# Filler transposes on the tensor engine around the index matmuls and before the last expert step

A Trainium2 kernel in raw Bass, reviewed for correctness before it was run.

## The reference

~~~python
import math
import jax, jax.numpy as jnp
from jax import lax
import numpy as np
D_MODEL = 1024
BATCH = 1
SEQ = 256
DEPTH = 1
DEC_BATCH = 8
DEC_SEQ = 8
PAST_LEN = 1024
PAGE_SIZE = 128
HEAD_DIM = 64
N_FOX_HEADS = 8
N_MOBA_HEADS = 8
FOX_WIDTH = N_FOX_HEADS * HEAD_DIM
MOBA_WIDTH = N_MOBA_HEADS * HEAD_DIM
IN_WIDTH = 3 * FOX_WIDTH + N_FOX_HEADS + 3 * MOBA_WIDTH
FOX_QBLOCK = 128
MOBA_BLOCK = 256
MOBA_TOPK = 3
MOBA_QCHUNK = 16
T5_BUCKETS = 32
T5_MAX_DIST = 128
N_GROUPS = 4
EXPERTS_PER_GROUP = 8
N_EXPERTS = N_GROUPS * EXPERTS_PER_GROUP
TOPK_IN_GROUP = 2
D_EXPERT = D_MODEL // 4
MOE_ROW_BLOCK = 128
RMS_EPS = 1e-6
kernel_name = 'hymba_fox_moba_hmoe_decode_step'
def rmsnorm(x, g):
    xf = x.astype(jnp.float32)
    y = xf * lax.rsqrt(jnp.mean(xf * xf, axis=-1, keepdims=True) + RMS_EPS)
    return (y * g.astype(jnp.float32)).astype(x.dtype)
def ada_modulation(c, w_ada, b_ada):
    m = jnp.einsum('bd,de->be', jax.nn.silu(c), w_ada) + b_ada
    return jnp.split(m[:, None, :], 6, axis=-1)
def modulate(h, shift, scale):
    return h * (1.0 + scale) + shift
def masked_softmax(s, mask):
    return jax.nn.softmax(jnp.where(mask, s.astype(jnp.float32), -jnp.inf), axis=-1)
def t5_bucket(rel):
    max_exact = T5_BUCKETS // 2
    rel = jnp.maximum(rel, 0)
    relf = jnp.maximum(rel, 1).astype(jnp.float32)
    large = max_exact + (jnp.log(relf / max_exact) / math.log(T5_MAX_DIST / max_exact)
                         * (T5_BUCKETS - max_exact)).astype(jnp.int32)
    large = jnp.minimum(large, T5_BUCKETS - 1)
    return jnp.where(rel < max_exact, rel, large)
def project(h, w_in, b_forget):
    B, S, _ = h.shape
    z = jnp.einsum('bsd,de->bse', h, w_in)
    widths = [FOX_WIDTH] * 3 + [N_FOX_HEADS] + [MOBA_WIDTH] * 3
    cuts = [int(c) for c in np.cumsum(widths)[:-1]]
    fq, fk, fv, fg, mq, mk, mv = jnp.split(z, cuts, axis=-1)
    logf = jax.nn.log_sigmoid(fg.astype(jnp.float32) + b_forget.astype(jnp.float32))
    hf = lambda t: t.reshape(B, S, N_FOX_HEADS, HEAD_DIM)
    hm = lambda t: t.reshape(B, S, N_MOBA_HEADS, HEAD_DIM)
    return hf(fq), hf(fk), hf(fv), logf, hm(mq), hm(mk), hm(mv)
def fox_attend(q, k, v, fq, fk, q_pos, k_pos):
    s = jnp.einsum('bqhd,bthd->bhqt', q, k).astype(jnp.float32) * HEAD_DIM ** -0.5
    s = s + fq[..., :, None] - fk[..., None, :]
    p = masked_softmax(s, k_pos[None, :] <= q_pos[:, None])
    return jnp.einsum('bhqt,bthd->bqhd', p.astype(v.dtype), v)
def fox_prompt(q, k, v, logf):
    B, S, H, Dh = q.shape
    F = jnp.cumsum(logf, axis=1).transpose(0, 2, 1)
    pos = jnp.arange(S, dtype=jnp.int32)
    nqb = S // FOX_QBLOCK
    q_blk = q.reshape(B, nqb, FOX_QBLOCK, H, Dh).transpose(1, 0, 2, 3, 4)
    f_blk = F.reshape(B, H, nqb, FOX_QBLOCK).transpose(2, 0, 1, 3)
    p_blk = pos.reshape(nqb, FOX_QBLOCK)
    out = lax.map(lambda a: fox_attend(a[0], k, v, a[1], F, a[2], pos), (q_blk, f_blk, p_blk))
    return out.transpose(1, 0, 2, 3, 4).reshape(B, S, H * Dh)
def fox_sample(q, k, v, logf, cache_k, cache_v, cache_logf, page_table):
    DB, DS, H, Dh = q.shape
    past_k = cache_k[page_table].reshape(DB, -1, H, Dh)
    past_v = cache_v[page_table].reshape(DB, -1, H, Dh)
    past_l = cache_logf[page_table].reshape(DB, -1, H)
    past_len = past_k.shape[1]
    k_all = jnp.concatenate([past_k, k], axis=1)
    v_all = jnp.concatenate([past_v, v], axis=1)
    F = jnp.cumsum(jnp.concatenate([past_l.astype(jnp.float32), logf], axis=1), axis=1).transpose(0, 2, 1)
    k_pos = jnp.arange(past_len + DS, dtype=jnp.int32)
    q_pos = k_pos[past_len:]
    out = fox_attend(q, k_all, v_all, F[..., past_len:], F, q_pos, k_pos)
    return out.reshape(DB, DS, H * Dh)
def pad_to_blocks(t, n_blocks):
    pad = n_blocks * MOBA_BLOCK - t.shape[1]
    return jnp.pad(t, ((0, 0), (0, pad), (0, 0), (0, 0)))
def block_means(k_pad):
    B, T, H, Dh = k_pad.shape
    kb = k_pad.reshape(B, T // MOBA_BLOCK, MOBA_BLOCK, H, Dh).astype(jnp.float32)
    return kb.mean(axis=2).astype(k_pad.dtype)
def moba_attend(q, q_pos, k_pad, v_pad, k_mean, t5_bias):
    B, Q, H, Dh = q.shape
    NB = k_mean.shape[1]
    n_sel = min(MOBA_TOPK, NB)
    own = (q_pos // MOBA_BLOCK).astype(jnp.int32)
    gate = jnp.einsum('bqhd,bnhd->bhqn', q, k_mean).astype(jnp.float32)
    gate = jnp.where(jnp.arange(NB)[None, :] < own[:, None], gate, -jnp.inf)
    _, sel = lax.top_k(gate, n_sel)
    sel_ok = jnp.arange(n_sel)[None, :] < own[:, None]
    blk = jnp.concatenate([sel.astype(jnp.int32),
                           jnp.broadcast_to(own[:, None], (B, H, Q, 1))], axis=-1)
    blk_ok = jnp.concatenate([jnp.broadcast_to(sel_ok, (B, H, Q, n_sel)),
                              jnp.ones((B, H, Q, 1), dtype=bool)], axis=-1)
    ns = blk.shape[-1]
    kb = k_pad.reshape(B, NB, MOBA_BLOCK, H, Dh)
    vb = v_pad.reshape(B, NB, MOBA_BLOCK, H, Dh)
    bi = jnp.arange(B)[:, None, None, None]
    hi = jnp.arange(H)[None, :, None, None]
    kg = kb[bi, blk, :, hi]
    vg = vb[bi, blk, :, hi]
    key_pos = blk[..., None] * MOBA_BLOCK + jnp.arange(MOBA_BLOCK, dtype=jnp.int32)
    rel = q_pos[:, None, None] - key_pos
    mask = blk_ok[..., None] & (rel >= 0)
    bias = t5_bias.T[hi[..., None], t5_bucket(rel)].astype(jnp.float32)
    s = jnp.einsum('bqhd,bhqnkd->bhqnk', q, kg).astype(jnp.float32) * HEAD_DIM ** -0.5 + bias
    p = masked_softmax(s.reshape(B, H, Q, ns * MOBA_BLOCK), mask.reshape(B, H, Q, ns * MOBA_BLOCK))
    return jnp.einsum('bhqm,bhqmd->bqhd', p.astype(vg.dtype),
                      vg.reshape(B, H, Q, ns * MOBA_BLOCK, Dh))
def moba_prompt(q, k, v, t5_bias):
    B, S, H, Dh = q.shape
    nb = -(-S // MOBA_BLOCK)
    k_pad = pad_to_blocks(k, nb)
    v_pad = pad_to_blocks(v, nb)
    k_mean = block_means(k_pad)
    nqc = S // MOBA_QCHUNK
    q_c = q.reshape(B, nqc, MOBA_QCHUNK, H, Dh).transpose(1, 0, 2, 3, 4)
    p_c = jnp.arange(S, dtype=jnp.int32).reshape(nqc, MOBA_QCHUNK)
    out = lax.map(lambda a: moba_attend(a[0], a[1], k_pad, v_pad, k_mean, t5_bias), (q_c, p_c))
    return out.transpose(1, 0, 2, 3, 4).reshape(B, S, H * Dh)
def moba_sample(q, k, v, cache_k, cache_v, page_table, t5_bias):
    DB, DS, H, Dh = q.shape
    past_k = cache_k[page_table].reshape(DB, -1, H, Dh)
    past_v = cache_v[page_table].reshape(DB, -1, H, Dh)
    past_len = past_k.shape[1]
    nb = -(-(past_len + DS) // MOBA_BLOCK)
    k_pad = pad_to_blocks(jnp.concatenate([past_k, k], axis=1), nb)
    v_pad = pad_to_blocks(jnp.concatenate([past_v, v], axis=1), nb)
    q_pos = past_len + jnp.arange(DS, dtype=jnp.int32)
    out = moba_attend(q, q_pos, k_pad, v_pad, block_means(k_pad), t5_bias)
    return out.reshape(DB, DS, H * Dh)
def merge_groups(o_fox, o_moba, g_fox, g_moba, w_out):
    o = jnp.concatenate([rmsnorm(o_fox, g_fox), rmsnorm(o_moba, g_moba)], axis=-1)
    return jnp.einsum('bse,ed->bsd', o, w_out)
def grouped_expert_mlp(h, expert_id, weight, w1, w3, w2):
    N, D = h.shape
    A = N * TOPK_IN_GROUP
    flat_e = expert_id.reshape(A).astype(jnp.int32)
    flat_tok = jnp.arange(A, dtype=jnp.int32) // TOPK_IN_GROUP
    flat_w = weight.reshape(A)
    order = jnp.argsort(flat_e)
    e_sorted = flat_e[order]
    tok_sorted = flat_tok[order]
    counts = jnp.bincount(flat_e, length=N_EXPERTS)
    start = jnp.cumsum(counts) - counts
    padded = (counts + MOE_ROW_BLOCK - 1) // MOE_ROW_BLOCK * MOE_ROW_BLOCK
    pend = jnp.cumsum(padded)
    pstart = pend - padded
    dest = pstart[e_sorted] + (jnp.arange(A, dtype=jnp.int32) - start[e_sorted])
    n_blocks = -(-(A + N_EXPERTS * (MOE_ROW_BLOCK - 1)) // MOE_ROW_BLOCK)
    rows = jnp.zeros((n_blocks * MOE_ROW_BLOCK, D), h.dtype).at[dest].set(h[tok_sorted])
    block_e = jnp.clip(jnp.searchsorted(pend, jnp.arange(n_blocks) * MOE_ROW_BLOCK, side='right'),
                       0, N_EXPERTS - 1)
    def block_mlp(a):
        xb, e = a
        return (jax.nn.silu(xb @ w1[e]) * (xb @ w3[e])) @ w2[e]
    y = lax.map(block_mlp, (rows.reshape(n_blocks, MOE_ROW_BLOCK, D), block_e)).reshape(-1, D)
    contrib = y[dest] * flat_w[order][:, None].astype(y.dtype)
    return jnp.zeros((N, D), y.dtype).at[tok_sorted].add(contrib)
def hier_moe(h, w_rg, b_rg, w_re, b_re, w1, w3, w2):
    N = h.shape[0]
    hf = h.astype(jnp.float32)
    g_logits = jnp.einsum('nd,dg->ng', hf, w_rg.astype(jnp.float32)) + b_rg.astype(jnp.float32)
    g_prob = jax.nn.softmax(g_logits, axis=-1)
    g_idx = jnp.argmax(g_logits, axis=-1)
    g_w = jnp.take_along_axis(g_prob, g_idx[:, None], axis=-1)
    e_logits = (jnp.einsum('nd,de->ne', hf, w_re.astype(jnp.float32)) + b_re.astype(jnp.float32))
    e_logits = jnp.take_along_axis(e_logits.reshape(N, N_GROUPS, EXPERTS_PER_GROUP),
                                   g_idx[:, None, None], axis=1)[:, 0]
    top_p, top_i = lax.top_k(jax.nn.softmax(e_logits, axis=-1), TOPK_IN_GROUP)
    top_p = top_p / jnp.sum(top_p, axis=-1, keepdims=True)
    expert_id = g_idx[:, None].astype(jnp.int32) * EXPERTS_PER_GROUP + top_i
    return grouped_expert_mlp(h, expert_id, g_w * top_p, w1, w3, w2)
def ffn_sublayer(x, shift, scale, gate, g, w_rg, b_rg, w_re, b_re, w1, w3, w2):
    B, S, D = x.shape
    h = modulate(rmsnorm(x, g), shift, scale)
    y = hier_moe(h.reshape(B * S, D), w_rg, b_rg, w_re, b_re, w1, w3, w2).reshape(B, S, D)
    return x + gate * y
def setup_inputs(seed: int = 0) -> dict:
    key = jax.random.key(seed)
    ks = jax.random.split(key, 32)
    D = D_MODEL
    n_pages = PAST_LEN // PAGE_SIZE
    n_used = DEC_BATCH * n_pages
    n_phys = (5 * n_used + 3) // 4
    nrm = lambda k, shape, s=1.0: s * jax.random.normal(k, shape, jnp.float32)
    page_table = jax.random.permutation(ks[7], n_phys)[:n_used].reshape(DEC_BATCH, n_pages).astype(jnp.int32)
    b_forget = jnp.broadcast_to(jnp.linspace(1.0, 5.0, N_FOX_HEADS), (DEPTH, N_FOX_HEADS)) \
        + nrm(ks[14], (DEPTH, N_FOX_HEADS), 0.1)
    return {
        'x_prompt': nrm(ks[0], (BATCH, SEQ, D)),
        'x_sample': nrm(ks[1], (DEC_BATCH, DEC_SEQ, D)),
        'cache_fox_k': nrm(ks[2], (DEPTH, n_phys, PAGE_SIZE, N_FOX_HEADS, HEAD_DIM)),
        'cache_fox_v': nrm(ks[3], (DEPTH, n_phys, PAGE_SIZE, N_FOX_HEADS, HEAD_DIM)),
        'cache_fox_logf': jax.nn.log_sigmoid(3.0 + nrm(ks[4], (DEPTH, n_phys, PAGE_SIZE, N_FOX_HEADS))),
        'cache_moba_k': nrm(ks[5], (DEPTH, n_phys, PAGE_SIZE, N_MOBA_HEADS, HEAD_DIM)),
        'cache_moba_v': nrm(ks[6], (DEPTH, n_phys, PAGE_SIZE, N_MOBA_HEADS, HEAD_DIM)),
        'page_table': page_table,
        'c_prompt': nrm(ks[8], (BATCH, D)),
        'c_sample': nrm(ks[9], (DEC_BATCH, D)),
        'w_ada': nrm(ks[10], (DEPTH, D, 6 * D), 0.5 * D ** -0.5),
        'b_ada': nrm(ks[11], (DEPTH, 6 * D), 0.02),
        'g_attn': 1.0 + nrm(ks[12], (DEPTH, D), 0.02),
        'w_in': nrm(ks[13], (DEPTH, D, IN_WIDTH), D ** -0.5),
        'b_forget': b_forget,
        'g_out_fox': 1.0 + nrm(ks[15], (DEPTH, FOX_WIDTH), 0.02),
        'g_out_moba': 1.0 + nrm(ks[16], (DEPTH, MOBA_WIDTH), 0.02),
        't5_bias': nrm(ks[17], (T5_BUCKETS, N_MOBA_HEADS), 0.3),
        'w_out': nrm(ks[18], (DEPTH, D, D), D ** -0.5),
        'g_ffn': 1.0 + nrm(ks[19], (DEPTH, D), 0.02),
        'w_router_group': nrm(ks[20], (DEPTH, D, N_GROUPS), D ** -0.5),
        'b_router_group': nrm(ks[21], (DEPTH, N_GROUPS), 0.01),
        'w_router_expert': nrm(ks[22], (DEPTH, D, N_EXPERTS), D ** -0.5),
        'b_router_expert': nrm(ks[23], (DEPTH, N_EXPERTS), 0.01),
        'w1': nrm(ks[24], (DEPTH, N_EXPERTS, D, D_EXPERT), D ** -0.5),
        'w3': nrm(ks[25], (DEPTH, N_EXPERTS, D, D_EXPERT), D ** -0.5),
        'w2': nrm(ks[26], (DEPTH, N_EXPERTS, D_EXPERT, D), D_EXPERT ** -0.5),
        'g_final': 1.0 + nrm(ks[27], (D,), 0.02),
    }
def reference(x_prompt, x_sample, cache_fox_k, cache_fox_v, cache_fox_logf, cache_moba_k, cache_moba_v,
              page_table, c_prompt, c_sample, w_ada, b_ada, g_attn, w_in, b_forget, g_out_fox, g_out_moba,
              t5_bias, w_out, g_ffn, w_router_group, b_router_group, w_router_expert, b_router_expert,
              w1, w3, w2, g_final):
    xp, xs = x_prompt, x_sample
    p_fk, p_fv, p_fl, p_mk, p_mv = [], [], [], [], []
    s_fk, s_fv, s_fl, s_mk, s_mv = [], [], [], [], []
    for l in range(DEPTH):
        mp = ada_modulation(c_prompt, w_ada[l], b_ada[l])
        ms = ada_modulation(c_sample, w_ada[l], b_ada[l])
        hp = modulate(rmsnorm(xp, g_attn[l]), mp[0], mp[1])
        fq, fk, fv, fl, mq, mk, mv = project(hp, w_in[l], b_forget[l])
        o = merge_groups(fox_prompt(fq, fk, fv, fl), moba_prompt(mq, mk, mv, t5_bias),
                         g_out_fox[l], g_out_moba[l], w_out[l])
        xp = xp + mp[2] * o
        p_fk.append(fk); p_fv.append(fv); p_fl.append(fl); p_mk.append(mk); p_mv.append(mv)
        hs = modulate(rmsnorm(xs, g_attn[l]), ms[0], ms[1])
        fq, fk, fv, fl, mq, mk, mv = project(hs, w_in[l], b_forget[l])
        o_fox = fox_sample(fq, fk, fv, fl, cache_fox_k[l], cache_fox_v[l], cache_fox_logf[l], page_table)
        o_moba = moba_sample(mq, mk, mv, cache_moba_k[l], cache_moba_v[l], page_table, t5_bias)
        xs = xs + ms[2] * merge_groups(o_fox, o_moba, g_out_fox[l], g_out_moba[l], w_out[l])
        s_fk.append(fk); s_fv.append(fv); s_fl.append(fl); s_mk.append(mk); s_mv.append(mv)
        xp = ffn_sublayer(xp, mp[3], mp[4], mp[5], g_ffn[l], w_router_group[l], b_router_group[l],
                          w_router_expert[l], b_router_expert[l], w1[l], w3[l], w2[l])
        xs = ffn_sublayer(xs, ms[3], ms[4], ms[5], g_ffn[l], w_router_group[l], b_router_group[l],
                          w_router_expert[l], b_router_expert[l], w1[l], w3[l], w2[l])
    y_prompt = rmsnorm(xp, g_final)
    y_sample = rmsnorm(xs, g_final)
    new_fox_k_prompt = jnp.stack(p_fk)
    new_fox_v_prompt = jnp.stack(p_fv)
    new_fox_logf_prompt = jnp.stack(p_fl)
    new_moba_k_prompt = jnp.stack(p_mk)
    new_moba_v_prompt = jnp.stack(p_mv)
    new_fox_k_sample = jnp.stack(s_fk)
    new_fox_v_sample = jnp.stack(s_fv)
    new_fox_logf_sample = jnp.stack(s_fl)
    new_moba_k_sample = jnp.stack(s_mk)
    new_moba_v_sample = jnp.stack(s_mv)
    return (y_prompt, y_sample, new_fox_k_prompt, new_fox_v_prompt, new_fox_logf_prompt,
            new_moba_k_prompt, new_moba_v_prompt, new_fox_k_sample, new_fox_v_sample,
            new_fox_logf_sample, new_moba_k_sample, new_moba_v_sample)
_drawn_inputs = setup_inputs
def setup_inputs(seed=0):
    import zlib
    import numpy as np
    out = dict(_drawn_inputs(seed))
    spreads = {}
    factors = {'g_attn': 2.99,
     'g_out_fox': 8.0,
     'g_out_moba': 8.0,
     'g_ffn': 4.374,
     'b_router_group': 8.0,
     'b_router_expert': 6.949,
     'g_final': 3.087}
    for name, (base, spread) in spreads.items():
        noise = np.random.default_rng([zlib.crc32(name.encode()), seed]).standard_normal(out[name].shape)
        drawn = base * np.exp(spread * noise) if base else spread * noise
        out[name] = __import__('jax').numpy.asarray(drawn.astype(out[name].dtype))
    for name, factor in factors.items():
        out[name] = (out[name] * factor).astype(out[name].dtype)
    return out
~~~

## The kernel before

This version passed the check below.

Parts that the change does not touch are left out, as marked.

~~~python
from contextlib import ExitStack
import numpy as np
import concourse.bass as bass
from concourse import mybir
F32 = mybir.dt.float32
I32 = mybir.dt.int32
U32 = mybir.dt.uint32
ALU = mybir.AluOpType
ACT = mybir.ActivationFunctionType
AX = mybir.AxisListType
P = 128
D = 1024
KC = D // P
NP = 256
NB = 8
NQ = 8
NS = NB * NQ
NT = NP + NS
TILES = [(0, P), (P, P), (2 * P, NS)]
H = 8
HD = 64
W = H * HD
PC = W // P
PAGES = 8
PAGE = 128
NSEQ = NB + 1
NEG = -1.0e30
EPS = 1e-6
NG, EPG = 4, 8
NE = NG * EPG
DE = 256
FC = DE // P
BLK = 64
ASSIGN = 2 * NT
SORTED = ASSIGN + BLK
MAXOV = (ASSIGN - 1) // BLK
BUCKETS = 32
MOD_SHIFT1, MOD_SCALE1, MOD_GATE1, MOD_SHIFT2, MOD_SCALE2, MOD_GATE2 = range(6)
CONST = {}
_at = 0
for _n, _w in [("ident", P), ("ones", P), ("pick", P), ("pick_own", P), ("causal", 2 * P), ("before", P),
# ... lines 42 to 44 left out
    if _n == "suf_lo":
        NCONST = _at
    CONST[_n] = (_at, _at + _w)
    _at += _w
NEARLY = CONST["back_no"][0] - NCONST
NLATE = P
REV = 256
FWD = 144
WROW = 384 + NQ + FWD
WREP = 32
def make_constants():
    c = np.zeros((P, NCONST + NEARLY + NLATE), np.float32)
    k, m = np.arange(P)[:, None], np.arange(P)[None, :]
    def put(name, v):
        a, b = CONST[name]
        c[:, a:b] = v
    put("ident", k == m)
    put("ones", 1.0)
    put("suf_lo", (k // 32 == m // 32) & (k > m))
# ... lines 64 to 96 left out
def trunk_kernel(nc, ins, outs):
# ... lines 98 to 103 left out
    scr_f = nc.dram_tensor("scr_f", (H, NP), F32).ap()
    scr_w = nc.dram_tensor("scr_w", (H, WREP, WROW), F32).ap()
    scr_h = nc.dram_tensor("scr_h", (NT, D), F32).ap()
    scr_g = nc.dram_tensor("scr_g", (NSEQ, D), F32).ap()
    scr_y = nc.dram_tensor("scr_y", (ASSIGN + MAXOV * BLK, D), F32).ap()
    y_halves = scr_y[0:ASSIGN, :].rearrange("r (h n) -> (r h) n", h=2)
    with ExitStack() as ctx:
        def sb(name, shape, dt=F32):
            return ctx.enter_context(nc.sbuf_tensor(name, shape, dt))
        def sem(name):
            return ctx.enter_context(nc.semaphore(name))
        RS = 3
        SLOT = 8 * D
        ES = 4
        ESLOT = 2 * KC * DE + FC * D
# ... lines 119 to 138 left out
        def const(name, rows=P):
            a, b = CONST[name]
            return cst[0:rows, a:b] if a < NCONST else early[0:rows, a - NCONST:b - NCONST]
        ident, ones = const("ident"), const("ones")
        modT = sb("modT", [P, 6 * KC, NSEQ])
        parT = sb("parT", [P, 72])
# ... lines 145 to 236 left out
        NJ = ASSIGN // P
# ... lines 238 to 245 left out
        A = region(3072, 192).rearrange("p (a t n) -> p a t n", a=2, t=3)
# ... lines 247 to 279 left out
        ps = [ctx.enter_context(nc.psum_tensor(f"ps{i}", [P, 512], F32)) for i in range(8)]
# ... lines 281 to 301 left out
        S = {n: sem(n) for n in names}
        rows_in = [(k_in[0], 32 * NB), (k_in[1], 32 * NB), (v_in[0], 32 * NB), (v_in[1], 32 * NB), (head_in, 64)]
        block = ctx.enter_context(nc.Block())
        HELD = ES + 2
        LOAD_TURNS = (NE - HELD) // HELD
        TURNS = LOAD_TURNS - 1
        FIRST = HELD + 1
        LAST = FIRST + TURNS * HELD
# ... lines 310 to 315 left out
        PROJ = ([(True, 2, j * P, j) for j in range(8)]
                + [(False, 3, 0, (0, t)) for t in range(3)] + [(True, 3, W + j * P, 8 + j) for j in range(4)]
                + [(True, 4, j * P, 12 + j) for j in range(4)] + [(False, 4, W, (1, t)) for t in range(3)])
        SAMPLE_VALUES = (10, 21)
        FIN_TILES = (2, 0, 1)
# ... lines 321 to 330 left out
        TOK_ROUNDS = ([(0, t, hf) for t in range(2) for hf in range(2)]
# ... lines 332 to 336 left out
        ADA_SLOT = [1, 2, 0, 0, 0, 1]
        ADA_FREE = [1, 1, 2, 3, 4, 3]
        ADA_IN = [2, 1, 2, 3, 4, 5]
        WIN_SLOT = {2: 0, 3: 1, 4: 2}
        WIN_IN = {2: 1, 3: 4, 4: 2}
# ... lines 342 to 345 left out
        OUT_ROUNDS = ([(m, 0, NP) for m in range(4)] + [(m, 0, NT) for m in range(4, KC)]
                      + [(m, NP, NT) for m in range(4)])
        OUT_BANK = [4, 5, 6, 7, 2, 3, 4, 5, 6, 7, 2, 3]
        KEY_BANK = [5, 5, 5, 6, 4, 6]
# ... lines 350 to 883 left out
        def _(v):
# ... lines 885 to 1049 left out
            def prompt_max(n):
# ... lines 1051 to 1053 left out
                if n >= 4:
                    v.wait_ge(S["pr_tp"], n - 3)
                bank = ps[2 * (n // 2 % 2) + n % 2]
                for j, (a, b, bias) in enumerate(((0, P, tab0), (P, 3 * P, tab))):
                    nc.vector.tensor_tensor_reduce(pr_p[n % 4][j], bank[:, a:b], bias, 1.0, NEG,
                                                   ALU.add, ALU.max, pr_m[:, n % 4, j:j + 1]
                                                   ).then_inc(S["pr_max"], 1)
# ... lines 1061 to 1164 left out
            def out_round(r):
                m, t0, t1 = OUT_ROUNDS[r]
                v.wait_ge(S["wo_mm"], r + 1)
                bank = ps[OUT_BANK[r]]
                if t1 == NT:
                    link(tt(so.rearrange("p (b i) -> p b i", b=NB),
                            bank[:, NP - t0:NT - t0].rearrange("p (b i) -> p b i", b=NB),
                            gate[:, m, 1:].unsqueeze(2).broadcast_to([P, NB, NQ]), ALU.mult))
                    last = tt(xT[:, m, NP:], xT[:, m, NP:], so, ALU.add)
                if t0 == 0:
                    if t1 == NT:
                        link(last)
                    last = stt(xT[:, m, 0:NP], bank[:, 0:NP], gate[:, m, 0:1], xT[:, m, 0:NP], ALU.mult, ALU.add)
                last.then_inc(S["wo_done"], 1)
                if t1 == NT:
# ... lines 1180 to 1374 left out
        def _(pe):
            mm, tp = nc.tensor.matmul, nc.tensor.transpose
            pe.wait_ge(cst_in, 16)
            pe.wait_ge(c_in, 32)
            for k in range(KC):
                last = tp(ps[4][:, k * NSEQ:(k + 1) * NSEQ], c_row[:, k * P:(k + 1) * P],
                          const("ident", NSEQ)[:, 0:NSEQ])
            last.then_inc(S["head_tp"], 1)
            pe.wait_ge(x_in, 32)
            for k in range(KC):
                if k >= 4:
                    pe.wait_ge(S["x_ev_a" if k % 2 == 0 else "x_ev_v"], (k - 4) // 2 + 1)
                for t, (t0, n) in enumerate(TILES):
                    last = tp(ps[k % 4][:, t0:t0 + n], x_tok[0:n, t, k * P:(k + 1) * P], const("ident", n)[:, 0:n])
                last.then_inc(S["x_tp"], 1)
            def sum_squares(bank, src, chunks, sig, base, done, freed=None):
                for j, k in enumerate(chunks):
                    pe.wait_ge(sig, base + k + 1)
                    last = mm(ps[bank][:, 0:NT], ones, src[:, k, :], start=(j == 0), stop=(j == len(chunks) - 1))
                    if j == 0 and freed is not None:
                        last.then_inc(freed, 1)
# ... lines 1396 to 1413 left out
            def ada_tp(m):
# ... lines 1415 to 1423 left out
                for hf in range(2):
                    last = tp(ps[4][:, hf * P:(hf + 1) * P], ada_row[m % 2][:, hf * P:(hf + 1) * P], ident)
                last.then_inc(S["mod_tp"], 1)
            pe.wait_ge(par_in, 16 * 5)
            tp(ps[5][:, 0:72], par_row, const("ident", 72)[:, 0:72]).then_inc(S["head_tp"], 1)
            pe.wait_ge(S["head_ev"], 2)
            sum_squares(5, sq1, range(KC), S["sq_done"], 0, S["ssq_done"])
# ... lines 1431 to 1443 left out
            def key_rows(r):
# ... lines 1445 to 1457 left out
                for c in range(PC):
                    last = tp(ps[KEY_BANK[r]][0:n, c * P:(c + 1) * P], qkT[:, 8 * g + 4 + c, t0:t0 + n], ident)
                    if r == 5 and c == 0:
                        last.then_inc(ring_free[2], 1)
                last.then_inc(S["ktok_tp"], 1)
            def forget_rows():
                pe.wait_ge(S["f_ready"], 2)
                pe.wait_ge(S["mod_ev"], 3)
                for t, (t0, n) in enumerate(TILES):
                    last = tp(ps[4][0:n, 256 + t * H:256 + (t + 1) * H], lfT[:, t0:t0 + n],
                              const("ident", H)[:, 0:H])
                last.then_inc(S["lf_tp"], 1)
            def page_suffix():
# ... lines 1471 to 1474 left out
                later = small[:, 128:256].rearrange("p (c h) -> p c h", c=16)
                bank = ps[5][:, :].rearrange("p (c t h) -> p c t h", c=16, t=4)
                mm(ps[5][:, :], ident, logf_tb, start=True, stop=False)
                mm(bank, const("suf_lo"), tsum.unsqueeze(2).broadcast_to([P, 16, 4, H]), start=False, stop=False)
                mm(bank, const("suf_page"), tsum.unsqueeze(2).broadcast_to([P, 16, 4, H]), start=False, stop=False)
                mm(bank, ones, later.unsqueeze(2).broadcast_to([P, 16, 4, H]), start=False, stop=True
                   ).then_inc(S["suf_mm"], 1)
            def table_rows():
# ... lines 1483 to 1488 left out
                for q in range(2):
                    for t in range(4):
                        last = tp(ps[5 + 2 * q][0:64, t * P:(t + 1) * P],
                                  suffix[:, 256 * q + 64 * t:256 * q + 64 * t + 64], ident)
                last.then_inc(S["tab_mm"], 1)
            def proj_round(r):
# ... lines 1495 to 1556 left out
                    pe.wait_ge(S["pr_max"], 3 * (2 * p - 3) + 2)
                else:
                    pe.wait_ge(S["tab_rows"], 3)
                c = 8 * (p // 4) + p % 4
                for q0, q1 in ((0, P), (P, NP)):
                    for r in range(2):
                        rows = slice(64 * r, 64 * r + 64)
                        last = mm(ps[2 * (p % 2) + r][:, q0:q0 + q1], qkT[rows, c, q0:q1], qkT[rows, c + 4, 0:q1],
                                  start=True, stop=True)
                last.then_inc(S["pr_smm"], 1)
            def prompt_transpose(n):
                pe.wait_ge(S["pr_norm"], n + 1)
                if n >= 2:
                    pe.wait_ge(S["pr_pt"], n - 1)
                a, b = pr_p[n % 4]
                for j, part in enumerate((a, b[:, 0:P], b[:, P:])):
                    last = tp(ps[4 + n % 2][:, j * P:(j + 1) * P], part, ident)
                last.then_inc(S["pr_tp"], 1)
            def prompt_pv(p):
                pe.wait_ge(S["pr_pt"], 2 * p + 2)
                if p >= 2:
                    pe.wait_ge(S["pr_out"], p - 1)
                o, g = ps[6 + p % 2], p // 4
                for (q0, q1), t, at in (((0, P), 0, 0), ((P, NP), 0, P), ((P, NP), 1, NP)):
                    for r in range(2):
                        col = (2 * (p % 4) + r) * HD
                        last = mm(o[64 * r:64 * r + 64, q0:q1], v_tok[:, g, t, col:col + HD],
                                  pr_pt[:, r, at:at + P], start=(at < NP), stop=(at != P))
                last.then_inc(S["pr_pv"], 1)
            pe.wait_ge(S["proj_a"], 11)
            pe.wait_ge(S["proj_v"], 11)
            pe.wait_ge(S["ktok_ev"], 6)
            prompt_scores(0)
            for p in range(8 + 2):
                if p < 7:
                    prompt_scores(p + 1)
                if p >= 2:
                    prompt_pv(p - 2)
                if 1 <= p < 9:
                    prompt_transpose(2 * p - 2)
                    prompt_transpose(2 * p - 1)
            def turn_keys(p):
                for g in range(2):
                    pe.wait_ge(k_in[g], 16 * 2 * (p + 1))
                    kd = slot[0][:, 4096 * g:4096 * g + 4096].rearrange("p (q t n) -> p q t n", q=2, t=4)
                    for k in range(8):
                        c, q = k // 2, k % 2
                        j = 8 * g + k
                        if j == 1 and 2 <= p < 4:
                            pe.wait_ge(S["var_done"], p)
                        if j >= 4:
                            pe.wait_ge(S["kt_v" if j % 2 else "kt_a"], 8 * p + (j - 4) // 2 + 1)
                        for t in range(4):
                            last = tp(ps[4 + k % 4][:, t * P:(t + 1) * P], kd[:, q, t, c * P:(c + 1) * P], ident)
                        last.then_inc(S["kt_tp"], 1)
            def pair_scores(p):
                pe.wait_ge(S["pick_set"], p + 1)
                if p:
                    pe.wait_ge(S["p_exp"], p)
                pk = pick_b[p % 2]
                mm(ps[2][:, 0:NS], pk, tab[:, D:], start=True, stop=False)
                mm(ps[2][:, 0:NS], pick_own_b[p % 2], const("own_mask", NS), start=False, stop=False)
                for q in range(2):
                    mm(ps[q][:, :], pk, tab[:, 512 * q:512 * q + 512], start=True, stop=False)
                for g in range(2):
                    pe.wait_ge(S["kt_a"], 8 * p + 4 * g + 4)
                    pe.wait_ge(S["kt_v"], 8 * p + 4 * g + 4)
                    for c in range(PC):
                        mm(ps[2][32 * c:32 * c + 32, 0:NS], q_blk[:, g, p, c, :], k_own[:, PC * g + c, :],
                           start=False, stop=(g == 1))
                    for q in range(2):
                        for c in range(PC):
                            last = mm(ps[q][32 * c:32 * c + 32, :], q_blk[:, g, p, c, :],
                                      kt[g][:, c, 512 * q:512 * q + 512], start=False, stop=(g == 1))
                last.then_inc(S["s_mm"], 1)
            def turn_pair(p):
                pe.wait_ge(S["p_exp"], p + 1)
                pe.wait_ge(S["kt_a"], 8 * min(p + 2, NB))
                pe.wait_ge(S["kt_v"], 8 * min(p + 2, NB))
                for q in range(2):
                    for t in range(4):
                        last = tp(ps[6 + q][:, t * P:(t + 1) * P], p_nat[:, 512 * q + P * t:512 * q + P * t + P], ident)
                    last.then_inc(S["p_tp"], 1)
                tp(ps[4][0:NS, 0:P], p_nat[:, D:], ident).then_inc(S["p_tp"], 1)
            def pair_values(p):
                pe.wait_ge(v_in[p % 2], 64 * (p // 2 + 1))
                if p:
                    pe.wait_ge(S["o_done"], 4 * p)
                vv = slot[1 + p % 2].rearrange("p (g q t n) -> p q t g n", g=2, q=2, t=4)
                for q in range(2):
                    pe.wait_ge(S["p_ev"], 3 * p + q + 1)
                    for t in range(4):
                        for c in range(PC):
                            mm(ps[3][32 * c:32 * c + 32, 0:2 * P].rearrange("p (g n) -> p g n", g=2),
                               p_turn[:, q, t, 32 * c:32 * c + 32], vv[:, q, t, :, c * P:(c + 1) * P],
                               start=(q == 0 and t == 0), stop=False)
                pe.wait_ge(S["p_ev"], 3 * p + 3)
                for c in range(PC):
                    last = mm(ps[3][32 * c:32 * c + 32, 0:2 * P].rearrange("p (g n) -> p g n", g=2),
                              p_own[:, 32 * c:32 * c + 32], v_tok[0:NS, :, 2, c * P:(c + 1) * P],
                              start=False, stop=True)
                last.then_inc(S["v_done"], 1)
            def turn_output(p):
                pe.wait_ge(S["o_set"], p + 1)
                for g in range(2):
                    last = tp(ps[3][:, 2 * P + g * P:2 * P + (g + 1) * P], o_nat[:, g * P:(g + 1) * P], ident)
                last.then_inc(S["o_tp"], 1)
            def prompt_square_sums(g):
                pe.wait_ge(S["osq"], 4 * g + 4)
                for j in range(PC):
                    last = mm(ps[5][:, 0:NP], ones, sq_early[j], start=(j == 0), stop=(j == PC - 1))
                last.then_inc(S["ossq"], 1)
            pe.wait_ge(S["pr_out"], 8)
            pe.wait_ge(S["pick_set"], 1)
            pe.wait_ge(S["tab_rows"], 4)
            mm(ps[2][:, 64:68], pick_b[0], tab_sum, start=True, stop=True).then_inc(S["cb_mm"], 1)
            pe.wait_ge(S["q_set"], 2)
            turn_keys(0)
            pe.wait_ge(S["cb_done"], 1)
            pair_scores(0)
            for p in range(NB):
                if p + 1 < NB:
                    turn_keys(p + 1)
                if p:
                    turn_output(p - 1)
                if p + 1 < NB:
                    pair_scores(p + 1)
                if p < 2:
                    prompt_square_sums(p)
                turn_pair(p)
                pair_values(p)
            turn_output(NB - 1)
            pe.wait_ge(S["wo_in"], 16)
            pe.wait_ge(S["on_done"], KC)
            wv = slot[0].rearrange("p (k e) -> p k e", k=KC)
            def out_round(r):
                m, t0, t1 = OUT_ROUNDS[r]
                if r >= 6:
                    pe.wait_ge(S["wo_done"], r - 5)
                for k in range(KC):
                    last = mm(ps[OUT_BANK[r]][:, 0:t1 - t0], wv[:, k, m * P:(m + 1) * P], oT[:, k, t0:t1],
                              start=(k == 0), stop=(k == KC - 1))
                last.then_inc(S["wo_mm"], 1)
            out_round(0)
            for g in range(2):
                pe.wait_ge(S["osq_s"], g + 1)
                for k in range(g * PC, (g + 1) * PC):
                    last = mm(ps[g][:, 0:NS], ones, sq[:, k, NP:], start=(k % PC == 0), stop=(k % PC == PC - 1))
                last.then_inc(S["ossq_s"], 1)
            for r in range(1, 4):
                out_round(r)
            pe.wait_ge(S["on_done"], KC + 2)
            for r in range(4, 9):
                out_round(r)
            for k in range(KC):
                pe.wait_ge(S["sq2"], k + 1)
                last = mm(ps[0][:, 0:NP], ones, sq[:, k, 0:NP], start=(k == 0), stop=(k == KC - 1))
            last.then_inc(S["ssq2"], 1)
            for r in range(9, 12):
                out_round(r)
            for j, k in enumerate((4, 5, 6, 7, 0, 1, 2, 3)):
                pe.wait_ge(S["sq2"], 9 + k if k < 4 else 8)
                last = mm(ps[1][:, 0:NS], ones, sq[:, k, NP:], start=(j == 0), stop=(j == KC - 1))
                if j == 0:
                    last.then_inc(S["wo_read"], 1)
            last.then_inc(S["ssq2"], 1)
            def tok_turn(r):
                which, t, hf = TOK_ROUNDS[r]
                src = (xT, hT)[which]
                t0, n = TILES[t]
                if r >= 4:
                    pe.wait_ge(S["htok_ev"], r - 3)
                for c in range(4):
                    last = tp(ps[4 + r % 4][0:n, c * P:(c + 1) * P], src[:, 4 * hf + c, t0:t0 + n], ident)
                last.then_inc(S["htok_tp"], 1)
            pe.wait_ge(S["wo_done"], 12)
            for r in range(4):
                tok_turn(r)
            for k in range(KC):
                pe.wait_ge(S["h2_prompt"], k + 1)
                for t, (t0, n) in enumerate(TILES[0:2]):
                    mm(ps[1 + t][0:n, 0:36], hT[:, k, t0:t0 + n], wr[:, k, :], start=(k == 0), stop=(k == KC - 1))
            pe.wait_ge(S["h2_normed"], KC + 1)
            for k in range(KC):
                last = mm(ps[3][0:NS, 0:36], hT[:, k, NP:], wr[:, k, :], start=(k == 0), stop=(k == KC - 1))
            last.then_inc(S["r_mm"], 1)
            for r in range(4, 12):
                tok_turn(r)
            pe.wait_ge(S["sel_rdy"], 1)
            mm(ps[2][:, 0:96], const("before"), Asum, start=True, stop=False)
            mm(ps[2][:, 32:96], ones, Asum[:, 0:2, :], start=False, stop=False)
            mm(ps[2][:, 64:96], ones, Asum[:, 0, :], start=False, stop=True)
            for t in range(3):
                last = mm(ps[2][:, 96:128], ones, Asum[:, t, :], start=(t == 0), stop=(t == 2))
            last.then_inc(S["rank_mm"], 1)
            gate2 = modT[:, MOD_GATE2 * KC:(MOD_GATE2 + 1) * KC, :]
            for k in range(KC):
                last = tp(ps[k // 4][0:NSEQ, k % 4 * P:(k % 4 + 1) * P], gate2[:, k, :], ident)
            last.then_inc(S["g2_tp"], 1)
            pe.wait_ge(S["g2_ev"], 2)
            pe.wait_ge(S["slot"], 1)
            for i in range(6):
                last = mm(ps[3][:, 0:NJ], at_col[:, i, :], tok_in[:, i, :], start=(i == 0), stop=(i == 5))
            last.then_inc(S["idx_mm"], 1)
            pe.wait_ge(S["slot"], 2)
            for half in range(2):
                for i in range(6):
                    last = mm(ps[3][BLK * half:BLK * half + BLK, 32:64], at_rank[:, i, :],
                              row_val[:, i // 3, i % 3, :], start=(i == 0), stop=(i == 5))
            last.then_inc(S["idx_mm"], 1)
            def turn_rows(j):
                pe.wait_ge(rows_in[j][0], rows_in[j][1] + 16)
                if j >= 2:
                    pe.wait_ge(S["sorted_a"], j - 1)
                    pe.wait_ge(S["sorted_v"], j - 1)
                for hf in range(2):
                    for k in range(4):
                        last = tp(ps[4 + 2 * (j % 2) + hf][:, k * P:(k + 1) * P],
                                  h_rows[j].rearrange("p (n k) -> p k n", k=KC)[:, 4 * hf + k], ident)
                    last.then_inc(S["sort_tp"], 1)
            def block_hidden(k, par, done):
                w = w13_of[k]
                for c in range(KC):
                    for f in range(FC):
                        o = ps[par][BLK * f:BLK * f + BLK, 0:DE].rearrange("t (a n) -> t a n", a=2)
                        last = mm(o, h_cur[:, par, c, :], w[:, c, f], start=(c == 0), stop=(c == KC - 1))
                last.then_inc(done, 1)
            def block_turn(par):
                tp(ps[6][:, 0:P], hid[:, par, :], ident).then_inc(S["hid_tp"], 1)
            def block_out(k, par, freed):
                for f in range(FC):
                    for hf in range(2):
                        last = mm(ps[2 + par][BLK * hf:BLK * hf + BLK, :], hid_t[:, par, f, :],
                                  w2_rows[k][f][:, 512 * hf:512 * hf + 512], start=(f == 0), stop=(f == FC - 1))
                last.then_inc(freed, 1)
            def step_hidden(e, par, k, used):
                pe.wait_ge(w13_in[k], used * 32)
                pe.wait_ge(S["hx"], e + 1)
                if not (isinstance(e, int) and e < 2):
                    pe.wait_ge(S["hid"], e * 4 - 4)
                block_hidden(k, par, S["h_mm"])
            def step_out(e, par, k, used):
                pe.wait_ge(S["hid_t"], e + 1)
                pe.wait_ge(w2_in[k], used * 16 * W2_PARTS[k])
                if not (isinstance(e, int) and e < 2):
                    pe.wait_ge(S["y_ev_a"], e - 1)
                    pe.wait_ge(S["y_ev_v"], e - 1)
                block_out(k, par, out_mm)
            def step_turn(e, par):
                pe.wait_ge(S["hid"], e * 4 + 4)
                if not (isinstance(e, int) and e < 1):
                    pe.wait_ge(S["hid_t"], e)
                block_turn(par)
            def pe_step(e):
                step_hidden(e, e % 2, *place(e))
                step_turn(e - 1, (e - 1) % 2)
                if e >= 2:
                    step_out(e - 2, e % 2, *place(e - 2))
            for j in range(ASSIGN // P):
                turn_rows(j)
            step_hidden(0, 0, *place(0))
            for e in range(1, FIRST):
                pe_step(e)
            with pe.Fori(0, TURNS) as turn:
                for k in range(HELD):
                    e = turn * HELD + FIRST + k
                    par = (FIRST + k) % 2
                    step_hidden(e, par, *place_in_turn(turn, k))
                    step_turn(e - 1, 1 - par)
                    step_out(e - 2, par, *place_in_turn(turn, k, 2))
            for e in range(LAST, NE):
                pe_step(e)
            step_turn(NE - 1, 1)
            step_out(NE - 2, 0, *place(NE - 2))
            step_out(NE - 1, 1, *place(NE - 1))
            pe.wait_ge(S["y_ev_a"], NE)
            pe.wait_ge(S["y_ev_v"], NE)
            nov = pe.value_load(nov_i[0:1, 0:1], min_val=0, max_val=MAXOV)
            with pe.If(nov > 0):
                with pe.Fori(0, nov) as i:
                    pe.wait_ge(S["ov_in"], i * 48 + 48)
                    pe.wait_ge(S["ov_hx"], i + 1)
                    block_hidden(0, 0, S["ov_h"])
                    pe.wait_ge(S["ov_hid"], i * 4 + 4)
                    block_turn(0)
                    pe.wait_ge(S["hid_t"], i + NE + 1)
                    pe.wait_ge(S["y_ev_a"], i + NE)
                    pe.wait_ge(S["y_ev_v"], i + NE)
                    block_out(0, 0, out_mm)
_INS = ['x_prompt', 'x_sample', 'cache_fox_k', 'cache_fox_v', 'cache_fox_logf', 'cache_moba_k', 'cache_moba_v',
        'page_table', 'c_prompt', 'c_sample', 'w_ada', 'b_ada', 'g_attn', 'w_in', 'b_forget', 'g_out_fox',
        'g_out_moba', 't5_bias', 'w_out', 'g_ffn', 'w_router_group', 'b_router_group', 'w_router_expert',
        'b_router_expert', 'w1', 'w3', 'w2', 'g_final']
_CONSTS = [('consts', make_constants), ('dist_onehot', make_distance_onehot), ('seq_onehot', make_sequence_onehot)]
_OUTS = [(1, NP, D), (NB, NQ, D),
         (1, 1, NP, H, HD), (1, 1, NP, H, HD), (1, 1, NP, H), (1, 1, NP, H, HD), (1, 1, NP, H, HD),
         (1, NB, NQ, H, HD), (1, NB, NQ, H, HD), (1, NB, NQ, H), (1, NB, NQ, H, HD), (1, NB, NQ, H, HD)]
def kernel(**inputs):
    import concourse.bacc as bacc
    from concourse.bass_utils import run_bass_kernel_spmd
    arrays = {n: np.ascontiguousarray(inputs[n]) for n in _INS}
    arrays.update({n: make() for n, make in _CONSTS})
    nc = bacc.Bacc("TRN2", target_bir_lowering=False, num_devices=1)
    ins = [nc.dram_tensor(n, a.shape, mybir.dt.from_np(a.dtype), kind="ExternalInput").ap()
           for n, a in arrays.items()]
    outs = [nc.dram_tensor(f"out_{i}", s, F32, kind="ExternalOutput").ap() for i, s in enumerate(_OUTS)]
    trunk_kernel(nc, ins, outs)
    r = run_bass_kernel_spmd(nc, [arrays], core_ids=[0])
    return tuple(r.results[0][f"out_{i}"] for i in range(len(_OUTS)))
~~~

## The change

The tensor engine clock falls back to half rate when the array sits idle, and the routing stage makes it wait on `slot` twice. The change adds `stay_warm`, which issues identity transposes whose results nobody uses, so the array stays busy until real work arrives. The filler writes columns 256 to 383 of a bank, clear of the live results in `ps[3]`, and goes to `ps[7]` near the end of the expert loop. No semaphore or result is meant to change.

~~~diff
--- before.py
+++ after.py
@@ -1753,12 +1753,17 @@
             for k in range(KC):
                 last = tp(ps[k // 4][0:NSEQ, k % 4 * P:(k % 4 + 1) * P], gate2[:, k, :], ident)
             last.then_inc(S["g2_tp"], 1)
             pe.wait_ge(S["g2_ev"], 2)
+            def stay_warm(bank, n):
+                for _ in range(n):
+                    tp(bank[:, 256:256 + P], ident, ident)
+            stay_warm(ps[3], 20)
             pe.wait_ge(S["slot"], 1)
             for i in range(6):
                 last = mm(ps[3][:, 0:NJ], at_col[:, i, :], tok_in[:, i, :], start=(i == 0), stop=(i == 5))
             last.then_inc(S["idx_mm"], 1)
+            stay_warm(ps[3], 36)
             pe.wait_ge(S["slot"], 2)
             for half in range(2):
                 for i in range(6):
                     last = mm(ps[3][BLK * half:BLK * half + BLK, 32:64], at_rank[:, i, :],
@@ -1824,8 +1829,10 @@
                     step_hidden(e, par, *place_in_turn(turn, k))
                     step_turn(e - 1, 1 - par)
                     step_out(e - 2, par, *place_in_turn(turn, k, 2))
             for e in range(LAST, NE):
+                if e == NE - 1:
+                    stay_warm(ps[7], 14)
                 pe_step(e)
             step_turn(NE - 1, 1)
             step_out(NE - 2, 0, *place(NE - 2))
             step_out(NE - 1, 1, *place(NE - 1))
~~~

## The check

The check is the build for the chip, then a run in the instruction-level simulator with its race detector on. The run must end, and the outputs must be finite and agree with the reference within bounds. The ways it can end:

A. it passes
B. a data race: two accesses to the same memory (SBUF, PSUM or DRAM) that nothing orders, a PSUM bank conflict among them
C. a semaphore race: a wait that different increments can meet, or an increment or clear that is not ordered with a wait and can change what the wait sees
D. deadlock or hang: instructions wait on each other for ever, whether the build finds the cycle, the simulator stops, or the run times out
E. NaN or inf turns up in an output or on the way
F. wrong values: finite, but they differ from the reference by more than the check allows
G. a read of memory that was never written or still holds another tile's data, or an access out of bounds
H. the build refuses the kernel: no space, an operand or instruction that the hardware rules do not allow, or a check of the builder such as low-precision accumulation
I. the chip stops the program with an error

## The review, before the run

The change adds only tensor-engine instructions. There are no new waits or increments, so semaphore counts are unchanged and no new deadlock or semaphore race can arise. The question is which banks the filler writes, and who may be using them at that moment.

**First call, `stay_warm(ps[3], 20)`.** The last use of `ps[3]` was the router matmul `mm(ps[3][0:NS, 0:36], ...)`. Its logits must be read before the selection exists, and the tensor engine has passed `pe.wait_ge(S["sel_rdy"], 1)` and `pe.wait_ge(S["g2_ev"], 2)`. Rank sums are in `ps[2]` and the gate rows in `ps[0]` and `ps[1]`. Nobody should be reading `ps[3]`. Safe.

**Second call, `stay_warm(ps[3], 36)`.** This is the place that deserves the least trust. Immediately before it, `last.then_inc(S["idx_mm"], 1)` announces that `ps[3][:, 0:NJ]` (NJ = 640/128 = 5 columns) is ready. `idx_mm` is raised separately after each of the two groups. That strongly suggests an engine waits for the value 1, copies the five columns out and starts the row gathers that `turn_rows` awaits.

Before the change, the tensor engine's next instruction was `pe.wait_ge(S["slot"], 2)`. It therefore left the bank alone until the other side had moved on. Now 36 transposes follow the increment with no wait between them.

Each transpose writes all 128 partitions of `ps[3]`, columns 256:384. An fp32 bank is 512 columns, so this is the same 2 KiB bank and the same four quadrants as the index columns. Disjoint columns protect the values but not the access. The Trainium skill's PSUM page says a TensorE write and a VectorE or ScalarE access to one bank and quadrant collide whatever the columns.

Nothing orders the index copy against the 36 writes. The copy is released by the increment just before them, and the wait on `slot` comes after them.

Other places in the kernel keep whole-bank discipline. `cb_done` is awaited before `ps[2][:, 0:NS]` is written although the earlier result sits at 64:68. `forget_rows` waits on `mod_ev` before using columns 256 and up of `ps[4]`. `turn_output` writes `ps[3]` columns 256 and up only after `o_set`. The new call breaks that pattern.

The reader's code is not shown. If it waits for `idx_mm` at 2 for both results, the filler precedes the second group in program order and no conflict exists. A checker that compared bytes only would also accept it.

**Third call, `stay_warm(ps[7], 14)`.** `ps[7]` was last written by `turn_rows(3)`. Its readers finish before later work on the same engines raises `hid`, `y_ev_a` and `y_ev_v`, which the tensor engine has awaited many times by step 31. The expert steps use `ps[0]` and `ps[1]` for hidden values, `ps[6]` for the turn and `ps[2]` and `ps[3]` for output. LAST = 7 + 3*6 = 25, so `e == NE - 1` occurs once, outside the `Fori`. Safe from the visible code.

**Accumulation bits.** A transpose may clear written-bits over the bank. The index group has closed at `stop=(i == 5)`, the next group begins with its own start, and no group is open in `ps[7]`. Data in columns 0:5 is kept. Safe.

**Shapes and operands.** `ident` is a 128 by 128 fp32 SBUF constant, still used later by `block_turn`. The output is 128 fp32 columns inside one bank. The call form matches existing transposes. No NaN source and no build rule is touched.

**Later reuse.** The second group's result at 32:64 is followed by no filler in `ps[3]`. `block_out` returns to that bank only well after the gathers and first steps.

Chances: A 0.30, B 0.63, C 0.01, D 0.01, E 0.01, F 0.01, G 0.01, H 0.01, I 0.01.

Forecast: B

## The result

The version failed with a data race.

~~~text
PsumBankConflict: PSUM bank conflict (core 0): DVE READ(ps3) and the earlier PE WRITE(ps3) both use PSUM bank 3, partitions 0-31, and nothing orders them: the earlier instruction is PE instruction #1994 and engine DVE is only synchronized with PE instructions through #1975. Two engines may not access one 2048-byte PSUM bank within the same 32-partition quadrant at the same time, reads included and whether or not their bytes overlap (here partitions 0-127 on PE and 0-127 on DVE): the bank is one single-ported RAM per partition and the hardware does not arbitrate. On trn2 the NEFF runs to completion and NRT reports TRAINIUM_NC_ERROR_TYPE_PSUM_COLLISION (NRT_EXEC_COMPLETED_WITH_ERR, code 1004), a colliding read can return corrupted data and a colliding Activation or DVE write is mostly dropped; measured for every pairing of a PE write, an Activation read or write and a DVE read or write in one block, clean across quadrants and across banks. Order the two with a semaphore wait, or put them on different banks. (neuron-cc's scheduler fences such pairs, in a pass concourse does not run; Tile serializes the accesses to each PSUM bank.)
Prior Instruction I-5969 :  PE Matmult out=[dt.float32@ps3_set+256:[[512, 128], [1, 128]]] in=[dt.float32@cst_set:[[1028, 128], [1, 128]], dt.float32@cst_set:[[1028, 128], [1, 128]]] start_tensor_calc=True stop_tensor_calc=True is_transpose=True tile_size=(128, 128) tile_position=(0, 0) 
Current Instruction I-3050 : DVE TensorCopy wait:S[idx_mm]>=1 out=[dt.uint32@row_tok_set:[[5, 128], [1, 5]]] in=[dt.float32@ps3_set:[[512, 128], [1, 5]]]  update:S[idx]++1
~~~

## The repair

A later version passed the same check. Against the failing version:

~~~diff
--- before.py
+++ after.py
@@ -1751,24 +1751,25 @@
             last.then_inc(S["rank_mm"], 1)
             gate2 = modT[:, MOD_GATE2 * KC:(MOD_GATE2 + 1) * KC, :]
             for k in range(KC):
                 last = tp(ps[k // 4][0:NSEQ, k % 4 * P:(k % 4 + 1) * P], gate2[:, k, :], ident)
             last.then_inc(S["g2_tp"], 1)
             pe.wait_ge(S["g2_ev"], 2)
             def stay_warm(bank, n):
                 for _ in range(n):
                     tp(bank[:, 256:256 + P], ident, ident)
-            stay_warm(ps[3], 20)
+            pe.wait_ge(S["htok_ev"], 12)
+            stay_warm(ps[7], 20)
             pe.wait_ge(S["slot"], 1)
             for i in range(6):
                 last = mm(ps[3][:, 0:NJ], at_col[:, i, :], tok_in[:, i, :], start=(i == 0), stop=(i == 5))
             last.then_inc(S["idx_mm"], 1)
-            stay_warm(ps[3], 36)
+            stay_warm(ps[7], 36)
             pe.wait_ge(S["slot"], 2)
             for half in range(2):
                 for i in range(6):
                     last = mm(ps[3][BLK * half:BLK * half + BLK, 32:64], at_rank[:, i, :],
                               row_val[:, i // 3, i % 3, :], start=(i == 0), stop=(i == 5))
             last.then_inc(S["idx_mm"], 1)
             def turn_rows(j):
                 pe.wait_ge(rows_in[j][0], rows_in[j][1] + 16)
                 if j >= 2:
~~~

## Which parts matter

Each of these was run through the same check:

- only the part of the repair at lines 1760 to 1760 (from `stay_warm(ps[3], 20)`) of the failing version: failed with a data race, as before
- only the part of the repair at lines 1765 to 1765 (from `stay_warm(ps[3], 36)`) of the failing version: passed the check

## Why

The fault is the second filler call, placed directly after the increment that publishes the first index result:

`last.then_inc(S["idx_mm"], 1)`
`stay_warm(ps[3], 36)`
`pe.wait_ge(S["slot"], 2)`

Order of events:

1. The tensor engine writes the row indices into `ps[3][:, 0:NJ]`. NJ is 640/128 = 5. The last of the six matmuls raises `idx_mm` to 1.
2. The Vector engine's TensorCopy, shown by the tool as `wait:S[idx_mm]>=1`, is now free to read those five columns of `ps[3]`.
3. The tensor engine does not stop. Its next instructions are 36 transposes into `ps[3][:, 256:384]`. The tool prints that output as `ps3_set+256:[[512, 128], [1, 128]]`.
4. The next wait, `slot` at 2, comes only after the fillers, so nothing holds them back until the copy is done.

The columns are disjoint: 0 to 4 against 256 to 383. But 512 fp32 columns make one bank, and both accesses cover partitions 0 to 127, so they share bank 3 in all four quadrants.

The message says the Vector engine is synchronized with the tensor engine through #1975 and that the conflicting write is #1994. The copy's wait orders it after everything up to the increment, so a transpose beyond that point cannot come from the first call of 20, which precedes the index matmuls. It is a filler of the second call. If #1975 is the incrementing matmul and the fillers are numbered consecutively after it, #1994 is the 19th of 36.

Before the change, the tensor engine's next step after the increment was the `slot` wait at 2, and only then did it write columns 32:64 of `ps[3]`. That version passed, so that wait does order the later group behind the copy. The lines that raise `slot` are left out above.

The repair has two parts, and the runs of parts decide between them.

- Changing the second call to `stay_warm(ps[7], 36)` alone passed. It is a real cure: the fillers now write bank 7 while the Vector engine reads bank 3. The conflicting access is gone, not hidden.
- The other part, at the first call, adds `pe.wait_ge(S["htok_ev"], 12)` and changes it to `stay_warm(ps[7], 20)`. Alone it failed with the same kind of race. The first call in `ps[3]` was never the fault, because the passing partial run keeps it there.

The `htok_ev` wait belongs to moving the first call to bank 7. `tok_turn(11)` writes `ps[4 + 11 % 4]`, which is `ps[7]`, and that result must be copied out before fillers overwrite the bank. A count of 12 means all twelve rounds are evacuated.

The evidence does not settle two things. One is whether the 20 fillers in `ps[7]` would race without that wait (not run). The other is which left-out line already orders `ps[7]` for the 36 fillers in the partial run, which has no `htok_ev` wait there. The third call, `stay_warm(ps[7], 14)`, is unchanged in the passing versions and has nothing to do with the fault.

## On a chip

It can do real harm on a chip. The Trainium skill, "PSUM — Partial Sum Buffer", reports that a TensorE write and a VectorE read of one bank and quadrant raise `PSUM_COLLISION` (status 1004) even at disjoint columns, and that the colliding read mostly returns wrong data; here that read is the copy of row indices into `row_tok`. Whether the two overlap in a given run depends on timing, and no chip run is shown.

## The review in hindsight

The review was right, and it named the exact call. The deciding step was to ask what the tensor engine does between raising `idx_mm` and its next wait: "Now 36 transposes follow the increment with no wait between them." It then judged the conflict by bank and quadrant instead of by column, which is why the offset of 256 in `stay_warm` did not reassure it.

It also supported the reading from the kernel's own habits, such as the `o_set` wait before `turn_output` writes the upper columns of `ps[3]`.

It left one question open, whether the reader might wait for `idx_mm` at 2. That code is left out above, and two separate increments made a reader at 1 the likelier case. The tool message closes it with `wait:S[idx_mm]>=1`. Its clearing of the first call in `ps[3]` was confirmed by the partial run that keeps that call and passes. No real flaw shows.

## What to carry to other kernels

When filler or warm-up matmuls are added, look at the semaphore increments before them, starting with the last: whatever they release may still be using that bank while the filler writes. Check PSUM by bank and 32-partition quadrant, since unused columns of a bank are not free while another engine is reading or writing the same quadrants of it. A wait that follows the filler does not protect the bank; put the filler in a bank where no other engine's access is in flight and no accumulation group is open, and confirm that the bank's previous result has been evacuated.
